# A change to a kernel

A Trainium2 kernel in Tile. Each change is traced through the code before it is run; then its result is given, and at the end why.

## The inputs

From the reference program:

~~~python
D_MODEL = 1024
BATCH = 1
SEQ = 256
DEPTH = 2
A_HEADS = 4
A_KEY_DIM = 128
A_VAL_DIM = 128
A_KEY_WIDTH = A_HEADS * A_KEY_DIM
A_WIDTH = A_HEADS * A_VAL_DIM
HGRN_CHUNK = 64
B_WIDTH = D_MODEL - A_WIDTH
B_BLOCKS = 8
B_BLOCK_DIM = B_WIDTH // B_BLOCKS
B_CONV = 4
RG_C = 8.0
C_HEADS = 16
C_HEAD_DIM = D_MODEL // C_HEADS
Q_BLOCK = 128
D_FF = 2816
FFN_CONV = 3
EPS = 1e-6
N_EVEN = (DEPTH + 1) // 2
N_ODD = DEPTH // 2
EVEN_SIZES = (A_KEY_WIDTH, A_KEY_WIDTH, A_WIDTH, A_WIDTH, B_WIDTH, B_WIDTH)
EVEN_IN = sum(EVEN_SIZES)
ODD_SIZES = (D_MODEL, D_MODEL, D_MODEL, C_HEADS)
ODD_IN = sum(ODD_SIZES)
N_MIXERS = 2
N_EVEN_2 = (DEPTH + 1) // 2
N_ODD_2 = DEPTH // 2
MLA_HEADS = 16
QK_NOPE = 64
QK_ROPE = 32
V_DIM = 64
Q_LORA = 384
KV_LORA = 256
MLA_IN = Q_LORA + KV_LORA + QK_ROPE
ROPE_THETA = 10000.0
NEG_INF = -1e30
S5_GROUP = 16
S5_GROUPS = D_MODEL // S5_GROUP
S5_STATE = 64
DT_MIN = 0.001
DT_MAX = 0.1
N_EXPERTS = 8
TOP_K = 2
D_FF_EXPERT = 3584
def setup_inputs(seed=0):
    out = dict(first_inputs(seed))
    for name, value in second_inputs(seed + 1).items():
        if name != "x":
            out[name + "_2"] = value
    return out
def setup_inputs(seed=0):
    import zlib
    import numpy as np
    out = dict(_drawn_inputs(seed))
    spreads = {}
    factors = {'hgrn_lb_logits': 4.924,
     'rg_ba': 8.0,
     'rg_bx': 8.0,
     'ffn_conv_b': 3.364,
     'mix_norm_2': 2.893,
     'mla_q_norm_2': 8.0,
     'mla_kv_norm_2': 5.224,
     's5_lambda_re_2': 64.0,
     's5_lambda_im_2': 26.824,
     's5_log_dt_2': 39.2,
     's5_b_re_2': 59.384,
     's5_b_im_2': 50.248,
     's5_c_re_2': 29.936,
     's5_c_im_2': 51.24,
     'ffn_norm_2': 3.825}
    for name, (base, spread) in spreads.items():
        noise = np.random.default_rng([zlib.crc32(name.encode()), seed]).standard_normal(out[name].shape)
        drawn = base * np.exp(spread * noise) if base else spread * noise
        out[name] = __import__('jax').numpy.asarray(drawn.astype(out[name].dtype))
    for name, factor in factors.items():
        out[name] = (out[name] * factor).astype(out[name].dtype)
    return out
~~~

## The kernel

This version passes the check below. Parts that the changes do not touch are left out, as marked.

~~~python
import math
from contextlib import ExitStack
import numpy as np
import concourse.bass as bass
import concourse.bacc as _bacc
import concourse.tile as tile
from concourse import mybir
from concourse.bass_utils import run_bass_kernel_spmd
F32 = mybir.dt.float32
F32R = mybir.dt.float32r
BF16 = mybir.dt.bfloat16
I32 = mybir.dt.int32
# ... lines 13 to 17 left out
P = 128
T = 256
D = 1024
KC = D // P
# ... lines 22 to 41 left out
class _Pack:
    def __init__(self):
        self.parts, self.at, self.n = [], {}, 0
# ... lines 45 to 47 left out
        self.at[name] = (self.n, a.shape[1])
# ... lines 49 to 52 left out
def _kpc(w, c):
    k, n = w.shape
    return np.ascontiguousarray(w.reshape(k // P, P, n // c, c).transpose(2, 1, 0, 3))
# ... lines 56 to 68 left out
def layout(I):
    o = {}
    o["xT"] = np.ascontiguousarray(I["x"][0].T.reshape(KC, P, T).transpose(1, 0, 2))
    pk = _Pack()
# ... lines 73 to 96 left out
    pk.add("lre", half(I["s5_lambda_re_2"][0]))
    pk.add("lim", half(I["s5_lambda_im_2"][0]))
    pk.add("ldt", half(np.broadcast_to(I["s5_log_dt_2"][0][:, None], (64, 64))))
    o["pk"] = pk.array()
# ... lines 101 to 114 left out
    o["w_ev"] = _kpc(np.concatenate(order, axis=1), 256)
# ... lines 116 to 122 left out
    o["w_ov"] = _kpc(w[:, 2048:3072], 256)
    o["w_of"] = _kpc(w[:, 3072:], 16)[0]
    o["w_oo"] = _rows(I["odd_w_out"][0], 2)
    w = I["mla_w_in_2"][0]
    o["w_mi"] = _kpc(w[:, :512], 256)
    o["w_mi2"] = _kpc(w[:, 512:], 160)[0]
    w = I["mla_w_uq_2"][0].reshape(384, 16, 96)
    w = np.concatenate(
        [w[:, :, 64:80].reshape(384, 256), w[:, :, 80:].reshape(384, 256), w[:, :, :64].reshape(384, 1024)], axis=1
    )
    o["w_uq"] = _kpc(w, 512)
    w = I["mla_w_ukv_2"][0].reshape(256, 16, 2, 64).transpose(0, 2, 1, 3).reshape(256, 2048)
    o["w_ukv"] = _kpc(w, 1024)
    o["w_mo"] = _rows(I["mla_w_o_2"][0], 2)
    o["w_su"] = _pairs(I["ffn_w_gate_2"][0], I["ffn_w_up_2"][0])
    o["w_sd"] = _rows(I["ffn_w_down_2"][0], 2)
    o["w_s5"] = _kpc(I["s5_w_in_2"][0], 256)
    w = I["s5_w_glu_2"][0]
    o["w_gl"] = _pairs(w[:, :D], w[:, D:])
    bc = np.stack(
# ... lines 143 to 150 left out
    bc = bc.reshape(4, 8, 4, P, 16).transpose(1, 3, 0, 2, 4)
    o["s5bc"] = np.ascontiguousarray(bc.reshape(8, P, 4, 64))
    o["w_rt"] = np.ascontiguousarray(I["moe_w_router_2"][0].reshape(KC, P, 8).transpose(1, 0, 2))
    gu = np.empty((8, 7, 2, 2, P, 4, 512), np.float32)
    for t, n in enumerate(("moe_w_gate_2", "moe_w_up_2")):
        gu[:, :, t] = I[n][0].reshape(8, 2, 4, P, 7, 512).transpose(0, 4, 1, 3, 2, 5)
    o["w_me"] = gu
# ... lines 158 to 163 stand in the diff
        self.pk_at, self.cst_at = pk_at, cst_at
        nc = self.nc
# ... lines 166 to 173 stand in the diff
        self.ps_g = pool("ps_g", 2, space=PSUM)
        self.ps_m = pool("ps_m", 2, space=PSUM)
        self.x = self.big.tile([P, KC, T], F32, tag="x", name="x")
        nc.sync.dma_start(self.x, i["xT"])
        self.pkt = self.cp.tile(list(i["pk"].shape), F32, name="pkt")
        nc.sync.dma_start(self.pkt, i["pk"])
        self.cstt = self.cp.tile(list(i["cst"].shape), F32, name="cstt")
        nc.sync.dma_start(self.cstt, i["cst"])
        self.ident = self.c("ident")
        self.ones = self.cp.tile([P, P], F32, name="ones")
        nc.vector.memset(self.ones, 1.0)
        self.n = 0
        self.identb = self.cp.tile([P, P], BF16, name="identb")
        nc.vector.tensor_copy(self.identb, self.ident)
        self.amask = self.cp.tile([P, P], BF16, name="amask")
        nc.vector.tensor_copy(self.amask, self.c("amask"))
# ... lines 190 to 198 left out
    def tl(self, pool, tag, shape, dt=F32, bufs=None):
        return pool.tile(shape, dt, tag=tag, name=self.nm(tag), bufs=bufs)
    def dump(self, name, ap):
        if name in self.dbg:
            self.nc.sync.dma_start(self.dbg[name], ap)
    def mm(self, out, lhsT, rhs, start, stop):
        self.nc.tensor.matmul(out, lhsT, rhs, start=start, stop=stop)
    def weights(self, view):
        nc = self.nc
# ... lines 208 to 230 stand in the diff
        self.mm(out, ah, bl, False, False)
        self.mm(out, al, bh, False, stop)
    def fm_tile(self, w, x, ms, kc=KC):
        ps = self.tl(self.ps_g, "g", [P, len(ms), T])
        for n, m in enumerate(ms):
            for k in range(kc):
                self.mm3(
                    ps[:, n, :],
                    (m(w[0], k), m(w[1], k)),
                    (x[0][:, k, :], x[1][:, k, :]),
                    k == 0,
                    k == kc - 1,
                )
        return ps
    def split(self, hi, lo, src):
        self.nc.scalar.activation(hi, src, AF.Copy)
        self.nc.vector.tensor_sub(lo, src, hi.bitcast(F32))
    def xpair(self, tag, n=KC):
        hi = self.tl(self.act, "xh", [P, n, T], F32R)
        lo = self.tl(self.act, "xl", [P, n, T], F32R)
        return hi, lo
    def rsqrt(self, src, width, shape):
        nc = self.nc
        v = self.tl(self.tmp, "rs_v", shape)
        nc.vector.tensor_scalar(v, src, 1.0 / width, EPS, op0=ALU.mult, op1=ALU.add)
        y = self.tl(self.tmp, "rs_y", shape)
        s = self.tl(self.tmp, "rs_s", shape, I32)
        nc.vector.tensor_scalar(s, v.bitcast(I32), 1, None, op0=ALU.logical_shift_right)
        nc.vector.tensor_scalar(y.bitcast(I32), s, -1.0, 1597463007.0, op0=ALU.mult, op1=ALU.add)
        t = self.tl(self.tmp, "rs_t", shape)
# ... lines 261 to 271 left out
    def rstd_rows(self, ps, width):
# ... lines 273 to 275 left out
        bc = self.tl(self.ps_m, "m", [P, T])
# ... lines 277 to 282 left out
    def prenorm(self, gain, sums=None):
        nc = self.nc
        if sums is None:
            sums = self.tl(self.ps_m, "m", [P, 2])
# ... lines 287 to 289 left out
        hi, lo = self.xpair("h")
# ... lines 291 to 295 left out
    def postnorm_add(self, acc, gain):
        with self.tc.tile_pool(name="pn", bufs=1) as pn:
            return self.postnorm_add_(pn, acc, gain)
    def postnorm_add_(self, pn, acc, gain):
        nc = self.nc
        sums = self.tl(self.ps_m, "m", [P, 2])
        mg = self.tl(pn, "mg", [P, KC, T])
        for c in range(KC):
            src = acc[c // 2][:, c % 2, :]
# ... lines 305 to 326 left out
    def even_block(self):
        with self.tc.tile_pool(name="ev", bufs=1) as ev:
            acc = self.even_mix(ev)
        return self.postnorm_add(acc, "ng01")
    def even_mix(self, ev, l=0):
        nc = self.nc
        i = self.i
        tmp = self.tmp
        S = [P, 4, T]
# ... lines 336 to 354 left out
        sp = self.tl(tmp, "sp", [P, 4])
# ... lines 356 to 359 left out
        nc.vector.tensor_tensor(sp, sp, z, op=ALU.add)
        nc.vector.tensor_scalar(sp, sp, 8.0, None, op0=ALU.mult)
# ... lines 362 to 372 left out
        for t in range(2):
            ps = fm(t)
            sg = self.tl(ev, "sg2", [P, 2, T], bufs=2)
# ... lines 376 to 406 left out
        for t in range(2):
            ps = fm(4 + t)
            sg = self.tl(ev, "sg2", [P, 2, T], bufs=2)
# ... lines 410 to 435 left out
        th = self.tl(ev, "e4", S, bufs=11)
# ... lines 437 to 440 left out
        nc.vector.tensor_scalar(rc, th, 1.0, None, op0=ALU.add)
        nc.vector.reciprocal(rc, rc)
        nc.vector.tensor_tensor(th, th, rc, op=ALU.mult)
        nc.scalar.activation(th, th, AF.Sqrt, scale=2.0)
        nc.vector.tensor_tensor(ig, ig, xf, op=ALU.mult)
        nc.vector.tensor_tensor(ig, ig, th, op=ALU.mult)
# ... lines 447 to 489 left out
        st = self.tl(ev, "hst", [P, 3, 4, P])
# ... lines 491 to 508 left out
        on = self.tl(ev, "e4", [P, 2, 4, P], bufs=11)
# ... lines 510 to 533 left out
        acc = self.acc_banks()
# ... lines 535 to 550 left out
    def ffn(self, h, w_up, w_down, act, side=()):
        i = self.i
        side = list(side)
        with self.tc.tile_pool(name="ff", bufs=2) as ff:
            acc = self.acc_banks()
            held = {}
            def downs(t):
                w = self.weights(i[w_down][t])
                for kk in range(2):
                    j = 2 * t + kk
                    a = held.pop(j)
                    for m in range(KC):
                        self.mm3(
                            acc[m // 2][:, m % 2, :],
                            tuple(x[:, kk, m * P : (m + 1) * P] for x in w),
                            a,
                            j == 0 and m % 2 == 0,
                            j == NFF - 1 and m % 2 == 1,
                        )
            for j in range(NFF):
                w = self.weights(i[w_up][j])
                ps = self.fm_tile(w, h, [lambda t, k, m=m: t[:, k, m, :] for m in range(2)])
                ge = act(ff, j, ps)
                ah = self.tl(ff, "ah", [P, T], F32R, bufs=4)
                al = self.tl(ff, "al", [P, T], F32R, bufs=4)
                self.split(ah, al, ge)
                held[j] = (ah, al)
                if side and j % 2 == 0:
                    side.pop(0)()
                if j >= 3 and j % 2 == 1:
                    downs((j - 3) // 2)
            downs(NFF // 2 - 1)
        return acc
    def conv_ffn(self, l, sums, side=()):
        nc = self.nc
        def act(ff, j, ps):
            hc = self.tl(ff, "hc", [P, 2, T])
            for m in range(2):
                c = j + NFF * m
                nc.scalar.activation(
                    hc[:, m, :], ps[:, m, :], AF.Identity, bias=self.g("fcb%d" % l, c), scale=self.g("fcw%d2" % l, c)
                )
                for s in (1, 2):
                    nc.vector.scalar_tensor_tensor(
                        hc[:, m, s:],
                        ps[:, m, : T - s],
                        self.g("fcw%d%d" % (l, 2 - s), c),
                        hc[:, m, s:],
                        op0=ALU.mult,
                        op1=ALU.add,
                    )
            ge = self.tl(ff, "ge", [P, T])
            nc.scalar.activation(ge, hc[:, 0, :], AF.Gelu_apprx_tanh)
            nc.vector.tensor_tensor(ge, ge, hc[:, 1, :], op=ALU.mult)
            return ge
# ... lines 606 to 612 stand in the diff
            nc.scalar.activation(ge, ps[:, 0, :], AF.Silu)
# ... lines 614 to 620 stand in the diff
        s2 = self.tl(self.ps_m, "m", [P, 2])
        for c in range(KC):
            nc.vector.tensor_tensor(self.x[:, c, :], self.x[:, c, :], acc[c // 2][:, c % 2, :], op=ALU.add)
            self.sq_sum(s2, self.x[:, c, :], c == 0, c == KC - 1)
        return s2
    def attend(self, ap, qa, ka, vt, kd, hd, po):
        nc = self.nc
        sc = self.tl(self.ps_m, "m", [P, 384])
        q, k = qa[:kd, hd, :], ka[:kd, hd, :]
        self.mm(sc[:, 0:128], q[:, 0:128], k[:, 0:128], True, False)
        self.mm(sc[:, 0:128], self.identb, self.amask, False, True)
        self.mm(sc[:, 128:384], q[:, 128:256], k, True, False)
        self.mm(sc[:, 256:384], self.identb, self.amask, False, True)
        mx = self.tl(ap, "mx", [P, 2])
        nc.vector.reduce_max(mx[:, 0:1], sc[:, 0:128], axis=AX.X)
        nc.vector.reduce_max(mx[:, 1:2], sc[:, 128:384], axis=AX.X)
# ... lines 637 to 645 left out
        pt = self.tl(self.ps_m, "m", [P, 384])
        for b, t in ((0, 0), (1, 1), (2, 1)):
            self.mm(pt[:, b * P : (b + 1) * P], p[:, b * P : (b + 1) * P], dg[:, t, :], True, True)
        pts = self.tl(ap, "pts", [P, 384])
        nc.scalar.activation(pts, pt, AF.Copy)
        r = slice(64 * (hd % 2), 64 * (hd % 2) + 64)
        self.mm(po[r, :], vt[:, 0, hd * 64 : hd * 64 + 64], pts[:, 0:256], True, False)
        self.mm(po[r, 128:256], vt[:, 1, hd * 64 : hd * 64 + 64], pts[:, 256:384], False, True)
# ... lines 654 to 662 left out
    def fox(self, sums):
# ... lines 664 to 666 left out
        with self.tc.tile_pool(name="fx", bufs=2) as ap:
# ... lines 668 to 676 left out
            S = [16, T]
# ... lines 678 to 710 left out
            acc = self.acc_banks()
# ... lines 712 to 725 left out
    def rint_sub(self, out, v, t):
        nc = self.nc
        M = 12582912.0
        nc.vector.tensor_scalar(t, v, M, M, op0=ALU.add, op1=ALU.subtract)
        nc.vector.tensor_tensor(out, v, t, op=ALU.subtract)
    def turns(self, out, ang, shape, hi_terms=4, lo_terms=3):
        nc = self.nc
        mk = lambda n, dt=F32: self.tl(self.tmp, "tn" + n, shape, dt, bufs=1)
        hi, lo, v, t, f = mk("h"), mk("l"), mk("v"), mk("t"), mk("f")
        nc.vector.tensor_scalar(hi.bitcast(I32), ang.bitcast(I32), -4096, None, op0=ALU.bitwise_and)
        nc.vector.tensor_tensor(lo, ang, hi, op=ALU.subtract)
        cs = INV2PI_PARTS
        nc.vector.memset(out, 0.0)
        for src, k in [(hi, c) for c in cs[:hi_terms]] + [(lo, c) for c in cs[:lo_terms]]:
# ... lines 740 to 743 left out
    def sin_cos(self, sn, cs, trn, shape):
        nc = self.nc
        v = self.tl(self.tmp, "tnv", shape, bufs=1)
        t = self.tl(self.tmp, "tnt", shape, bufs=1)
        nc.scalar.activation(sn, trn, AF.Sin, scale=TWO_PI)
        nc.vector.tensor_scalar(v, trn, 0.25, None, op0=ALU.add)
        self.rint_sub(v, v, t)
        nc.scalar.activation(cs, v, AF.Sin, scale=TWO_PI)
    def rope_tables(self):
        nc = self.nc
        tmp = self.tmp
# ... lines 755 to 778 left out
    def rotate(self, ap, n, rows, a, b, oa, ob, scale):
        nc = self.nc
        S = [rows, n, T]
        sn, cs = (t[:rows].rearrange("p (o t) -> p o t", o=1).to_broadcast(S) for t in self.rope)
        t1 = self.tl(ap, "rt1", S, bufs=1)
        t2 = self.tl(ap, "rt2", S, bufs=1)
        nc.vector.scalar_tensor_tensor(t1, a, scale, cs, op0=ALU.mult, op1=ALU.mult)
        nc.vector.scalar_tensor_tensor(t2, b, scale, sn, op0=ALU.mult, op1=ALU.mult)
        nc.vector.tensor_tensor(oa, t1, t2, op=ALU.subtract)
        nc.vector.scalar_tensor_tensor(t1, b, scale, cs, op0=ALU.mult, op1=ALU.mult)
        nc.vector.scalar_tensor_tensor(t2, a, scale, sn, op0=ALU.mult, op1=ALU.mult)
        nc.vector.tensor_tensor(ob, t1, t2, op=ALU.add)
    def mla(self, sums):
# ... lines 792 to 795 left out
        with self.tc.tile_pool(name="ml", bufs=2) as ap:
# ... lines 797 to 803 left out
            def lat(ps, m):
                if m < 3:
                    self.sq_sum(sq, ps, m == 0, m == 2)
                    nc.scalar.activation(cg[:, m, :], ps, AF.Copy, scale=self.g("qn", m))
                else:
                    self.sq_sum(skv, ps, m == 3, m == 4)
                    nc.scalar.activation(cg[:, m, :], ps, AF.Copy, scale=self.g("kvn", m - 3))
            for t in range(2):
                w = self.weights(i["w_mi"][t])
                ps = self.fm_tile(w, h, [lambda t, k, m=m: t[:, k, m * P : (m + 1) * P] for m in range(2)])
                for m in range(2):
                    lat(ps[:, m, :], 2 * t + m)
            w = self.weights(i["w_mi2"])
            ps = self.fm_tile(w, h, [lambda t, k: t[:, k, 0:P]])
            lat(ps[:, 0, :], 4)
            kp = self.tl(self.ps_g, "g", [32, T])
            for k in range(KC):
                self.mm3(kp, tuple(a[:, k, P:160] for a in w), tuple(a[:, k, :] for a in h), k == 0, k == KC - 1)
            kps = self.tl(ap, "kps", [32, T], bufs=1)
            nc.vector.tensor_copy(kps, kp)
            kd1 = self.tc.dram_tile([32, T], F32, name="kpe1")
# ... lines 825 to 829 left out
            kd2 = self.tc.dram_tile([16, 2, T], F32, name="kpe2")
            nc.sync.dma_start(kd2, kro)
            for b in range(2):
                nc.sync.dma_start(
                    ka[64 + 16 * b : 80 + 16 * b],
                    kd2[:, b, :].rearrange("r (o t) -> r o t", o=1).to_broadcast([16, 16, T]),
                )
            for sums_, m0, n, wid in ((sq, 0, 3, 384), (skv, 3, 2, 256)):
                rb = self.rstd_rows(sums_, wid)
                S = [P, n, T]
                hh = cg[:, m0 : m0 + n, :]
                nc.vector.tensor_tensor(hh, hh, rb.rearrange("p (o t) -> p o t", o=1).to_broadcast(S), op=ALU.mult)
                self.split(c[0][:, m0 : m0 + n, :], c[1][:, m0 : m0 + n, :], hh)
            w = self.weights(i["w_uq"][0])
            ms = lambda r: [lambda t, k, m=m: t[:, k, m * P : (m + 1) * P] for m in r]
            pa = self.fm_tile(w, c, ms((0, 1)), 3)
            pb = self.fm_tile(w, c, ms((2, 3)), 3)
            ab = self.tl(ap, "cg", [P, 2, 2, T], bufs=2)
            nc.scalar.activation(ab[:, 0], pa, AF.Copy)
            nc.scalar.activation(ab[:, 1], pb, AF.Copy)
            ro = self.tl(ap, "cg", [P, 2, 2, T], bufs=2)
            for a in range(2):
                x = slice(a, a + 1)
                self.rotate(ap, 1, P, ab[:, 0, x], ab[:, 1, x], ro[:, 0, x], ro[:, 1, x], scale)
            qd = self.tc.dram_tile([P, 2, 2, T], F32, name="qpe")
            nc.sync.dma_start(qd, ro)
            for b in range(2):
                for a in range(2):
                    nc.sync.dma_start(
                        qa[64 + 16 * b : 80 + 16 * b, 8 * a : 8 * a + 8, :],
                        qd[:, b, a, :].rearrange("(h r) t -> r h t", r=16),
                    )
            ckv = tuple(t[:, 3:5, :] for t in c)
            w = self.weights(i["w_ukv"][1])
            for n in range(2):
                for tt in range(2):
                    ps = self.tl(self.ps_g, "g", [P, 512])
                    for k in range(2):
                        self.mm3(
                            ps,
                            tuple(a[:, k, tt * P : (tt + 1) * P] for a in ckv),
                            tuple(a[:, k, n * 512 : (n + 1) * 512] for a in w),
                            k == 0,
                            k == 1,
                        )
                    nc.vector.tensor_copy(vt[:, tt, n * 512 : (n + 1) * 512], ps)
            o = self.xpair("att")
            acc = self.acc_banks()
            wk = self.weights(i["w_ukv"][0])
            for t in range(4):
                if t % 2 == 0:
                    wq = self.weights(i["w_uq"][1 + t // 2])
                pq = self.fm_tile(wq, c, ms((2 * t % 4, 2 * t % 4 + 1)), 3)
                pk = self.fm_tile(wk, ckv, ms((2 * t, 2 * t + 1)), 2)
                for m in range(2):
                    for b in range(2):
                        hd = 4 * t + 2 * m + b
                        nc.scalar.activation(qa[0:64, hd, :], pq[64 * b : 64 * b + 64, m, :], AF.Copy, scale=scale)
                        nc.vector.tensor_copy(ka[0:64, hd, :], pk[64 * b : 64 * b + 64, m, :])
            for j in range(KC):
                self.attend_pair(ap, qa, ka, vt, 96, j, o)
                if j % 2 == 1:
                    self.out_proj(acc, "w_mo", o, j // 2)
        return self.plain_add(acc)
    def acc_exp(self, out, v, shape):
        nc = self.nc
        mk = lambda n, dt=F32: self.tl(self.tmp, "ex" + n, shape, dt, bufs=1)
        n, r, t, p = mk("n"), mk("r"), mk("t"), mk("p", I32)
# ... lines 898 to 900 left out
        nc.vector.tensor_scalar(n, n, M, None, op0=ALU.subtract)
# ... lines 902 to 909 left out
    def cmul(self, outr, outi, ar, ai, br, bi, shape, pool, conj=False):
        nc = self.nc
        t1 = self.tl(pool, "cm1", shape)
        t2 = self.tl(pool, "cm2", shape)
        nc.vector.tensor_tensor(t1, ar, br, op=ALU.mult)
        nc.vector.tensor_tensor(t2, ai, bi, op=ALU.mult)
        nc.vector.tensor_tensor(outr, t1, t2, op=ALU.add if conj else ALU.subtract)
        t3 = self.tl(pool, "cm1", shape)
        t4 = self.tl(pool, "cm2", shape)
        nc.vector.tensor_tensor(t3, ai, br, op=ALU.mult)
        nc.vector.tensor_tensor(t4, ar, bi, op=ALU.mult)
        nc.vector.tensor_tensor(outi, t3, t4, op=ALU.subtract if conj else ALU.add)
    def s5_coeffs(self):
        nc = self.nc
        S = [P, 32]
        mk = lambda n: self.tl(self.tmp, "s5" + n, S, bufs=1)
# ... lines 926 to 931 stand in the diff
        nc.vector.tensor_tensor(v, lr, dt, op=ALU.mult)
        self.acc_exp(mag, v, S)
        nc.vector.tensor_tensor(v, li, dt, op=ALU.mult)
        self.turns(th, v, S)
        self.sin_cos(sc[:, 0, :], sc[:, 1, :], th, S)
        a = self.apow
        nc.vector.tensor_tensor(a[:, 0, 0, :], mag, sc[:, 1, :], op=ALU.mult)
        nc.vector.tensor_tensor(a[:, 0, 1, :], mag, sc[:, 0, :], op=ALU.mult)
        for k in range(3):
            x = (a[:, k, 0, :], a[:, k, 1, :])
            self.cmul(a[:, k + 1, 0, :], a[:, k + 1, 1, :], *x, *x, S, self.tmp)
        den, am = mk("den"), mk("am")
        nc.vector.tensor_tensor(den, lr, lr, op=ALU.mult)
        nc.vector.tensor_tensor(v, li, li, op=ALU.mult)
        nc.vector.tensor_tensor(den, den, v, op=ALU.add)
        nc.vector.reciprocal(den, den)
        nc.vector.tensor_scalar(am, a[:, 0, 0, :], 1.0, None, op0=ALU.subtract)
# ... lines 949 to 962 stand in the diff
        bc = self.tl(pool, "bc", [P, 4, 4, 16])
        nc.gpsimd.dma_start(bc.rearrange("p a j h -> p a (j h)"), self.i["s5bc"][c])
        def co(t, n, parts=slice(0, P)):
            rows = parts.stop - parts.start
            return t[parts, j].rearrange("p (j o) -> p j o", o=1).to_broadcast([rows, 4, n])
# ... lines 968 to 970 left out
        self.cmul(
            gr[:, :, 7, :], gi[:, :, 7, :], co(self.gam[:, 0, :], 16), co(self.gam[:, 1, :], 16), bc[:, 0], bc[:, 1], [P, 4, 16], pool
# ... lines 973 to 975 left out
        for ri, t in ((0, gr), (1, gi)):
            for b in range(2):
                r = slice(64 * b, 64 * b + 64)
                nc.gpsimd.tensor_copy(bd[r, ri, :, b, :], t[r, :, 7, :])
        for k, (dst, src) in enumerate(((slice(6, 7), slice(7, 8)), (slice(4, 6), slice(6, 8)), (slice(0, 4), slice(4, 8)))):
            n = 16 << k
            self.cmul(
# ... lines 983 to 986 left out
                fl(gr[:, :, src, :]),
                fl(gi[:, :, src, :]),
# ... lines 989 to 993 left out
        nc.gpsimd.tensor_copy(hr[:, :, 0, :], bc[:, 2])
        nc.gpsimd.tensor_scalar(hn[:, :, 0, :], bc[:, 3], -1.0, None, op0=ALU.mult)
        for k, dst, src in ((0, slice(1, 2), slice(0, 1)), (1, slice(2, 4), slice(0, 2)), (2, slice(4, 8), slice(0, 4)), (3, slice(8, 9), slice(0, 1))):
            n = 16 * (dst.stop - dst.start)
            self.cmul(
                fl(hr[:, :, dst, :]),
                fl(hn[:, :, dst, :]),
                fl(hr[:, :, src, :]),
                fl(hn[:, :, src, :]),
# ... lines 1003 to 1008 left out
        ps = self.tl(self.ps_m, "m", [P, P])
        for jj in range(4):
            r = slice(32 * jj, 32 * jj + 32)
            self.mm(ps[r, :], bd[:, 0, jj].rearrange("p a b -> p (a b)"), hr[:, jj, 0:8, :].rearrange("p a b -> p (a b)"), True, False)
            self.mm(ps[r, :], bd[:, 1, jj].rearrange("p a b -> p (a b)"), hn[:, jj, 0:8, :].rearrange("p a b -> p (a b)"), False, True)
        nc.scalar.activation(self.kk[:, c, :], ps, AF.Copy)
        ets = self.tl(pool, "ets", [P, 4, 2, P])
        for q in range(2):
            ps = self.tl(self.ps_m, "m", [P, 2, 2, P])
            for jj in range(2):
                for ri, t in ((0, gr), (1, gi)):
                    nc.tensor.transpose(ps[:, jj, ri, :], t[:, 2 * q + jj].rearrange("p a b -> p (a b)"), self.ident)
            nc.scalar.activation(ets[:, 2 * q : 2 * q + 2], ps, AF.Copy)
        nc.gpsimd.dma_start(self.et[c], ets)
        nc.gpsimd.dma_start(self.fd[c][:, 0], hr[:, :, 1:9, :].rearrange("p j k h -> p j (k h)"))
        nc.gpsimd.dma_start(self.fd[c][:, 1], hn[:, :, 1:9, :].rearrange("p j k h -> p j (k h)"))
    def s5(self, sums):
        nc = self.nc
        i = self.i
# ... lines 1028 to 1046 stand in the diff
                        U[16 * s : 16 * s + 16],
# ... lines 1048 to 1073 stand in the diff
                    W,
                    self.kk[:, c, :].rearrange("p (k x o) -> p k x o", k=8, x=1).to_broadcast([P, 8, 8, 16]),
                    self.c("gmask").rearrange("p (x g o) -> p x g o", x=1, g=8).to_broadcast([P, 8, 8, 16]),
                    op=ALU.mult,
                )
                W = W.rearrange("p k g o -> p k (g o)")
                nc.vector.scalar_tensor_tensor(
                    W[:, 0, :], self.ident, self.g("s5d", c), W[:, 0, :], op0=ALU.mult, op1=ALU.add
                )
                uc = u[:, c].rearrange("p s n -> p (s n)")
                if c % 2 == 0:
# ... lines 1085 to 1135 stand in the diff
                ps = self.fm_tile(w, (yh, yl), [lambda t, k, m=m: t[:, k, m, :] for m in range(2)])
                sg = self.tl(sp, "sg", [P, T])
                nc.scalar.activation(sg, ps[:, 1, :], AF.Sigmoid)
                nc.vector.tensor_tensor(sg, sg, ps[:, 0, :], op=ALU.mult)
                nc.vector.tensor_tensor(self.x[:, j, :], self.x[:, j, :], sg, op=ALU.add)
                self.sq_sum(s2, self.x[:, j, :], j == 0, j == KC - 1)
        return s2
    def route(self, mp, sums):
        nc = self.nc
        rb = self.rstd_rows(sums, D)
        h = self.tl(mp, "y", [P, KC, T], bufs=1)
        wr = self.tl(mp, "wr", [P, KC, 8], bufs=1)
        nc.sync.dma_start(wr, self.i["w_rt"])
        for c in range(KC):
            nc.vector.scalar_tensor_tensor(h[:, c, :], self.x[:, c, :], self.g("ffnn1", c), rb, op0=ALU.mult, op1=ALU.mult)
        lg = self.tl(mp, "lg", [P, 2, 8], bufs=1)
        ps = self.tl(self.ps_g, "g", [P, 2, 8])
        for t in range(2):
            for c in range(KC):
                self.mm(ps[:, t, :], h[:, c, t * P : (t + 1) * P], wr[:, c, :], c == 0, c == KC - 1)
# ... lines 1156 to 1159 left out
        for t in range(2):
            for q in range(2):
                for src in (h, self.x):
                    ps = self.tl(self.ps_g, "g", [P, 4, P])
                    for c in range(4):
                        nc.tensor.transpose(ps[:, c, :], src[:, 4 * q + c, t * P : (t + 1) * P], self.ident)
                    fl = ps.rearrange("p a b -> p (a b)")
                    sl = slice(512 * q, 512 * q + 512)
                    if src is h:
# ... lines 1169 to 1171 left out
        S = [P, 2, 8]
        mk = lambda n, s=S: self.tl(mp, "rt" + n, s, bufs=1)
        eq, oh1, oh2, lg2 = mk("eq"), mk("o1"), mk("o2"), mk("l2")
        m, ix = mk("m", [P, 2, 2]), mk("ix", [P, 2, 1])
# ... lines 1176 to 1197 left out
        ps = self.tl(self.ps_g, "g", [P, 3, 8])
# ... lines 1199 to 1219 left out
        for part, src in enumerate((hh, hl)):
# ... lines 1221 to 1232 left out
        ps = self.tl(self.ps_m, "m", [P, 3, P])
# ... lines 1234 to 1242 left out
    def expert_ffn(self, mp, e, xg, hooks):
        nc = self.nc
        i = self.i
        py = [self.tl(self.ps_g, "g", [P, 512]) for _ in range(2)]
# ... lines 1247 to 1261 left out
        for c in range(7):
# ... lines 1263 to 1286 left out
            th = self.tl(mp, "th", [P, 4, P], F32R)
# ... lines 1288 to 1310 left out
    def experts(self, mp, base, r):
# ... lines 1312 to 1314 left out
        for e in range(8):
# ... lines 1316 to 1319 left out
            if e < 7:
                hooks[4] = lambda e=e: nxt.append(self.expert_gather(mp, e + 1, base, r))
            py = self.expert_ffn(mp, e, g[0], hooks)
            pend = (self.expert_gate(mp, py, g[2]), g[1])
# ... lines 1324 to 1326 left out
    def moe(self, sums, out):
        nc = self.nc
        with self.tc.tile_pool(name="moe", bufs=2) as mp:
            r = self.route(mp, sums)
# ... lines 1331 to 1336 left out
            nc.sync.dma_start(fg, self.i["fng"].to_broadcast([P, D]))
# ... lines 1338 to 1343 left out
                nc.vector.scalar_tensor_tensor(xo[:, t, :], xo[:, t, :], rr[:, t : t + 1], fg, op0=ALU.mult, op1=ALU.mult)
            nc.sync.dma_start(out.rearrange("(t p) d -> p t d", p=P), xo)
def dense(n, tc, upto):
    s = n.even_block()
# ... lines 1348 to 1355 stand in the diff
    s = n.fox(s)
# ... lines 1357 to 1363 stand in the diff
    s = n.mla(s)
# ... lines 1365 to 1375 stand in the diff
    with ExitStack() as ctx:
        n = Net(ctx, tc, i, out, pk_at, cst_at, dbg or {})
        with tc.tile_pool(name="act", bufs=2) as n.act:
            s = dense(n, tc, upto)
        if upto >= 7:
            n.moe(s, out)
def kernel(**I):
    I = {k: np.asarray(v) for k, v in I.items()}
    arrays, pk_at, cst_at = layout(I)
    nc = _bacc.Bacc("TRN2", target_bir_lowering=False, num_devices=1)
    ins = {
        k: nc.dram_tensor(k, list(v.shape), mybir.dt.from_np(v.dtype), kind="ExternalInput").ap() for k, v in arrays.items()
# ... lines 1388 to 1395 left out
~~~

## The check

Each version is built for the chip and then run in the instruction-level simulator with its race detector on. The run must end, and the outputs must be finite and agree with the reference within bounds. A version can fail by a data race, a semaphore race, a deadlock, NaN or inf, wrong values, a read of memory that it has not written, or a refusal by the build. The simulator fills memory that was never written with NaN and refuses most reads of bytes that still belong to an earlier tile. Tile gives a tile its slot at its first write; tiles of one tag take their slots in the order in which the code first writes them, while other ready work may be reordered; a deadlock over slots is found when the kernel is built.

## Change 1, to the kernel above

~~~diff
--- before.py
+++ after.py
@@ -158,6 +158,12 @@
     o["w_md"] = np.ascontiguousarray(I["moe_w_down_2"][0].reshape(8, 14, 2, P, D).transpose(0, 1, 3, 2, 4))
     o["fng"] = I["final_norm_2"].reshape(1, D)
     return o, pk.at, cst.at
+class _Pieces:
+    def __init__(self, tiles, per):
+        self.tiles, self.per = tiles, per
+    def __getitem__(self, ix):
+        p, k, *rest = ix
+        return self.tiles[k // self.per][(p, k % self.per, *rest)]
 class Net:
     def __init__(self, ctx, tc, i, out, pk_at, cst_at, dbg):
         self.tc, self.nc, self.i, self.out, self.dbg = tc, tc.nc, i, out, dbg
@@ -166,8 +172,8 @@
         pool = lambda name, bufs, **k: ctx.enter_context(tc.tile_pool(name=name, bufs=bufs, **k))
         self.cp = pool("cp", 1)
         self.raw = pool("raw", 3)
-        self.whi = pool("whi", 3)
-        self.wlo = pool("wlo", 3)
+        self.whi = pool("whi", 4)
+        self.wlo = pool("wlo", 4)
         self.big = pool("big", 1)
         self.tmp = pool("tmp", 2)
         self.ps_acc = pool("ps_acc", 4, space=PSUM)
@@ -208,23 +214,27 @@
         shape = list(view.shape)
         n = int(np.prod(shape[1:]))
         raw = self.tl(self.raw, "raw", [P, n])
-        hi = self.tl(self.whi, "hi", [P, n], F32R)
-        lo = self.tl(self.wlo, "lo", [P, n], F32R)
         flat = view
         if len(shape) == 3:
             flat = view.rearrange("p a b -> p (a b)")
         elif len(shape) == 4:
             flat = view.rearrange("p a b c -> p (a b c)")
         nc.sync.dma_start(raw, flat)
-        nc.scalar.activation(hi, raw, AF.Copy)
-        nc.vector.tensor_sub(lo, raw, hi.bitcast(F32))
-        if len(shape) == 3:
-            f = lambda t: t.rearrange("p (a b) -> p a b", a=shape[1])
-        elif len(shape) == 4:
-            f = lambda t: t.rearrange("p (a b c) -> p a b c", a=shape[1], b=shape[2])
-        else:
-            f = lambda t: t
-        return f(hi), f(lo)
+        pieces = min(d for d in range(1, shape[1] + 1) if shape[1] % d == 0 and n // d <= 1024)
+        his, los = [], []
+        m, per = n // pieces, shape[1] // pieces
+        for q in range(pieces):
+            src = raw[:, q * m : (q + 1) * m]
+            hi = self.tl(self.whi, "hi", [P, m], F32R)
+            lo = self.tl(self.wlo, "lo", [P, m], F32R)
+            self.split(hi, lo, src)
+            for out, t in ((his, hi), (los, lo)):
+                if len(shape) == 4:
+                    t = t.rearrange("p (a b c) -> p a b c", a=per, b=shape[2])
+                else:
+                    t = t.rearrange("p (a b) -> p a b", a=per)
+                out.append(t)
+        return _Pieces(his, per), _Pieces(los, per)
     def mm3(self, out, a, b, start, stop):
         (ah, al), (bh, bl) = a, b
         self.mm(out, ah, bh, start, False)
@@ -606,7 +616,7 @@
         h = self.prenorm("ng%d2" % l, sums)
         acc = self.ffn(h, "w_fu%d" % l, "w_fd%d" % l, act, side)
         return self.postnorm_add(acc, "ng%d3" % l)
-    def swiglu(self, sums):
+    def swiglu(self, sums, side=()):
         nc = self.nc
         def act(ff, j, ps):
             ge = self.tl(ff, "ge", [P, T])
@@ -614,7 +624,7 @@
             nc.vector.tensor_tensor(ge, ge, ps[:, 1, :], op=ALU.mult)
             return ge
         h = self.prenorm("ffnn0", sums)
-        acc = self.ffn(h, "w_su", "w_sd", act)
+        acc = self.ffn(h, "w_su", "w_sd", act, side)
         return self.plain_add(acc)
     def plain_add(self, acc):
         nc = self.nc
@@ -926,6 +936,8 @@
         self.apow = self.cp.tile([P, 4, 2, 32], F32, name="apow")
         self.gam = self.cp.tile([P, 2, 32], F32, name="gam")
         self.kk = self.cp.tile([P, 8, P], F32, name="kk")
+        self.mag = self.cp.tile([P, 32], F32, name="mag")
+        self.turn = self.cp.tile([P, 32], F32, name="turn")
         lr, li = self.g("lre"), self.g("lim")
         dt, v, th, sc, mag = mk("dt"), mk("v"), mk("th"), self.tl(self.tmp, "s5sc", [P, 2, 32], bufs=1), mk("mag")
         self.acc_exp(dt, self.g("ldt"), S)
@@ -949,14 +961,49 @@
         self.cmul(self.gam[:, 0, :], self.gam[:, 1, :], am, a[:, 0, 1, :], lr, li, S, self.tmp, conj=True)
         for k in range(2):
             nc.vector.tensor_tensor(self.gam[:, k, :], self.gam[:, k, :], den, op=ALU.mult)
-        self.na8 = self.cp.tile([P, 2, 32], F32, name="na8")
-        nc.vector.tensor_scalar(self.na8[:, 0, :], a[:, 3, 1, :], -1.0, None, op0=ALU.mult)
-        nc.vector.tensor_copy(self.na8[:, 1, :], a[:, 3, 1, :])
-        self.ar8 = self.cp.tile([P, 2, 32], F32, name="ar8")
-        for k in range(2):
-            nc.vector.tensor_copy(self.ar8[:, k, :], a[:, 3, 0, :])
+        nc.vector.tensor_copy(self.mag, mag)
+        nc.vector.tensor_copy(self.turn, th)
         self.et = self.tc.dram_tile([8, P, 4, 2, P], F32, name="s5et")
         self.fd = self.tc.dram_tile([8, P, 2, 4, P], F32, name="s5fd")
+    def s5_tables(self, pool, work):
+        nc = self.nc
+        S = [P, 32]
+        mk = lambda n: self.tl(self.tmp, "s5" + n, S, bufs=1)
+        self.cosn = self.tl(pool, "cosn", [P, 32, 32], bufs=1)
+        self.sinn = self.tl(pool, "sinn", [P, 2, 32, 32], bufs=1)
+        self.rho = self.tl(pool, "rho", [P, 32, 32], bufs=1)
+        v, t = mk("v"), mk("th")
+        for k in range(3):
+            m = self.mag if k == 0 else v
+            nc.vector.tensor_tensor(v, m, m, op=ALU.mult)
+        nc.vector.tensor_copy(self.rho, v.rearrange("p (j o) -> p j o", o=1).to_broadcast([P, 32, 32]))
+        nc.vector.memset(self.rho[:, :, 0:1], 0.0)
+        nc.vector.tensor_scalar(v, self.turn, 8.0, None, op0=ALU.mult)
+        self.rint_sub(v, v, t)
+        C, Sn = self.cosn, self.sinn[:, 0]
+        nc.vector.memset(C[:, :, 0:1], 1.0)
+        nc.vector.memset(Sn[:, :, 0:1], 0.0)
+        ph = self.tl(self.tmp, "s5ph", [P, 2, 32], bufs=2)
+        self.sin_cos(ph[:, 1, :], ph[:, 0, :], v, S)
+        bc = lambda a, m: a.rearrange("p (j o) -> p j o", o=1).to_broadcast([P, 32, m])
+        for k in range(5):
+            m = 1 << k
+            self.cmul(
+                C[:, :, m : 2 * m],
+                Sn[:, :, m : 2 * m],
+                bc(ph[:, 0, :], m),
+                bc(ph[:, 1, :], m),
+                C[:, :, 0:m],
+                Sn[:, :, 0:m],
+                [P, 32, m],
+                work,
+            )
+            if k < 4:
+                p2 = self.tl(self.tmp, "s5ph", [P, 2, 32], bufs=2)
+                x = (ph[:, 0, :], ph[:, 1, :])
+                self.cmul(p2[:, 0, :], p2[:, 1, :], *x, *x, S, self.tmp)
+                ph = p2
+        nc.vector.tensor_scalar(self.sinn[:, 1], Sn, -1.0, None, op0=ALU.mult)
     def s5_unit(self, pool, c):
         nc = self.nc
         j = slice(4 * c, 4 * c + 4)
@@ -1028,19 +1075,16 @@
         h = self.prenorm("mixn1", sums)
         with self.tc.tile_pool(name="s5", bufs=2) as sp:
             u = self.tl(sp, "u", [P, KC, 8, 32], bufs=1)
-            e = self.tl(sp, "e", [P, 2, 32, 32], bufs=1)
-            X = self.tl(sp, "X", [P, 2, 32, 32], bufs=1)
             ud = self.tc.dram_tile([KC, P, 8, 32], F32, name="s5u")
-            yd = self.tc.dram_tile([2, P, 32, 32], F32, name="s5y")
+            yd = self.tc.dram_tile([4, P, 16, 32], F32, name="s5y")
             yh, yl = self.xpair("y")
             pcs = []
-            def project(f):
-                for t in (2 * f, 2 * f + 1):
-                    w = self.weights(i["w_s5"][t])
-                    ps = self.fm_tile(w, h, [lambda t, k, m=m: t[:, k, m * P : (m + 1) * P] for m in range(2)])
-                    nc.scalar.activation(u[:, 2 * t : 2 * t + 2], ps.rearrange("p m (n s) -> p m s n", s=8), AF.Copy)
-                U = self.tl(sp, "U", [P, 32, 32], bufs=1)
-                cs = slice(4 * f, 4 * f + 4)
+            def project(t):
+                w = self.weights(i["w_s5"][t])
+                ps = self.fm_tile(w, h, [lambda t, k, m=m: t[:, k, m * P : (m + 1) * P] for m in range(2)])
+                cs = slice(2 * t, 2 * t + 2)
+                nc.scalar.activation(u[:, cs], ps.rearrange("p m (n s) -> p m s n", s=8), AF.Copy)
+                U = self.tl(sp, "U", [P, 16, 32])
                 nc.sync.dma_start(ud[cs].rearrange("c p s n -> p c s n"), u[:, cs])
                 for s in range(8):
                     nc.sync.dma_start(
@@ -1048,26 +1092,43 @@
                         ud[cs, :, s, :].rearrange("c (g h) n -> h (c g) n", h=16),
                     )
                 return U
-            def drive(f, U):
-                for c in range(4 * f, 4 * f + 4):
+            def recur(t, U):
+                pe = self.tl(self.ps_m, "m", [P, 2, 8, 32])
+                for m in range(2):
                     et = self.tl(sp, "et", [P, 4, 2, P])
-                    nc.sync.dma_start(et, self.et[c])
-                    pe = self.tl(self.ps_m, "m", [P, 2, 4, 32])
+                    nc.sync.dma_start(et, self.et[2 * t + m])
                     for g in range(8):
                         r = slice(64 * (g % 2), 64 * (g % 2) + 64)
                         for ri in range(2):
-                            self.mm(pe[r, ri, g // 2, :], et[:, g // 2, ri, r], U[:, 8 * (c - 4 * f) + g, :], True, True)
-                    nc.vector.tensor_copy(e[:, :, 4 * c : 4 * c + 4, :], pe)
-            def recur(f):
-                js = slice(16 * f, 16 * f + 16)
-                nc.vector.memset(X[:, :, js, 0], 0.0)
-                for n in range(31):
-                    t1 = self.tl(sp, "xt1", [P, 2, 16])
-                    t2 = self.tl(sp, "xt2", [P, 2, 16])
-                    nc.vector.tensor_tensor(t1, self.ar8[:, :, js], X[:, :, js, n], op=ALU.mult)
-                    nc.vector.tensor_tensor(t2, self.na8[:, :, js], X[:, ::-1, js, n], op=ALU.mult)
-                    nc.vector.tensor_tensor(t1, t1, e[:, :, js, n], op=ALU.add)
-                    nc.vector.tensor_tensor(X[:, :, js, n + 1], t1, t2, op=ALU.add)
+                            self.mm(pe[r, ri, 4 * m + g // 2, :], et[:, g // 2, ri, r], U[:, 8 * m + g, :], True, True)
+                js = slice(8 * t, 8 * t + 8)
+                S = [P, 2, 8, 32]
+                S1 = [P, 2, 8, 31]
+                cs = self.cosn[:, js].rearrange("p (o j) n -> p o j n", o=1).to_broadcast(S)
+                sn = self.sinn[:, :, js]
+                t1 = self.tl(sp, "xt1", S)
+                t2 = self.tl(sp, "xt2", S, bufs=1)
+                z = self.tl(sp, "xz", S, bufs=1)
+                nc.vector.tensor_tensor(t1[:, :, :, 1:], pe[:, :, :, 0:31], cs[:, :, :, 1:], op=ALU.mult)
+                nc.vector.tensor_tensor(t2[:, :, :, 1:], pe[:, ::-1, :, 0:31], sn[:, :, :, 1:], op=ALU.mult)
+                nc.vector.memset(t1[:, :, :, 0:1], 0.0)
+                nc.vector.tensor_tensor(t1[:, :, :, 1:], t1[:, :, :, 1:], t2[:, :, :, 1:], op=ALU.add)
+                for ri in range(2):
+                    nc.vector.tensor_tensor_scan(
+                        z[:, ri].rearrange("p j n -> p (j n)"),
+                        self.rho[:, js].rearrange("p j n -> p (j n)"),
+                        t1[:, ri].rearrange("p j n -> p (j n)"),
+                        0.0,
+                        op0=ALU.mult,
+                        op1=ALU.add,
+                    )
+                t3 = self.tl(sp, "xt1", S)
+                t4 = self.tl(sp, "xt2", S, bufs=1)
+                X = self.tl(sp, "X", S)
+                nc.vector.tensor_tensor(t3, z, cs, op=ALU.mult)
+                nc.vector.tensor_tensor(t4, z[:, ::-1], sn, op=ALU.mult)
+                nc.vector.tensor_tensor(X, t3, t4, op=ALU.subtract)
+                return X
             def inner(c):
                 W = self.tl(sp, "W", [P, 8, 8, 16])
                 nc.vector.tensor_tensor(
@@ -1085,51 +1146,55 @@
                     pcs.append(self.tl(self.ps_acc, "acc", [P, 2, T]))
                 for k in range(8):
                     self.mm(pcs[-1][:, c % 2, 32 * k :], W[:, k], uc[:, : T - 32 * k], k == 0, k == 7)
-            def outer(f):
-                ys = self.tl(sp, "ys", [P, 32, 32], bufs=1)
-                yv = ys.rearrange("p (c j b) n -> p c j b n", c=4, b=2)
-                for c in range(4):
+            def outer(t, X):
+                ys = self.tl(sp, "ys", [P, 16, 32])
+                yv = ys.rearrange("p (c j b) n -> p c j b n", c=2, b=2)
+                for c in range(2):
                     fw = self.tl(sp, "fw", [P, 2, 4, P])
-                    nc.sync.dma_start(fw, self.fd[4 * f + c])
+                    nc.sync.dma_start(fw, self.fd[2 * t + c])
                     py = [self.tl(self.ps_m, "m", [P, 4, 32]) for _ in range(2)]
                     for jj in range(4):
                         for ri in range(2):
                             for b in range(2):
                                 r = slice(64 * b, 64 * b + 64)
-                                self.mm(
-                                    py[b][:, jj, :], fw[r, ri, jj, :], X[r, ri, 16 * f + 4 * c + jj, :], ri == 0, ri == 1
-                                )
+                                self.mm(py[b][:, jj, :], fw[r, ri, jj, :], X[r, ri, 4 * c + jj, :], ri == 0, ri == 1)
                     for b in range(2):
                         nc.scalar.activation(yv[:, c, :, b, :], py[b], AF.Copy)
-                nc.sync.dma_start(yd[f], ys)
-                yi = self.tl(sp, "yi", [P, 4, 8, 32], bufs=1)
-                src = yd[f].rearrange("(t o) (c g) n -> g o c t n", o=16, g=8)
+                nc.sync.dma_start(yd[t], ys)
+                yi = self.tl(sp, "yi", [P, 2, 8, 32])
+                src = yd[t].rearrange("(t o) (c g) n -> g o c t n", o=16, g=8)
                 for g in range(8):
                     nc.sync.dma_start(yi[16 * g : 16 * g + 16], src[g])
                 return yi
             def finish(f, yi):
-                for c in range(4 * f, 4 * f + 4):
-                    yc = yi[:, c - 4 * f].rearrange("p t n -> p (t n)")
+                for c in range(2 * f, 2 * f + 2):
+                    yc = yi[:, c - 2 * f].rearrange("p t n -> p (t n)")
                     nc.vector.tensor_tensor(yc, yc, pcs[c // 2][:, c % 2, :], op=ALU.add)
-                    yg = self.tl(sp, "yg", [P, T])
+                    yg = self.tl(sp, "sg", [P, T])
                     nc.scalar.activation(
                         yg.rearrange("p (n s) -> p n s", s=8), yc.rearrange("p (s n) -> p n s", s=8), AF.Gelu_apprx_tanh
                     )
                     self.split(yh[:, c, :], yl[:, c, :], yg)
-            U0 = project(0)
-            U1 = project(1)
-            drive(0, U0)
-            recur(0)
-            drive(1, U1)
-            for c in range(4):
+            Us, Xs, ys = {}, {}, {}
+            for t in range(4):
+                Us[t] = project(t)
+                if t >= 2:
+                    Xs[t - 2] = recur(t - 2, Us[t - 2])
+                if t >= 3:
+                    ys[t - 3] = outer(t - 3, Xs[t - 3])
+            for c in range(KC):
                 inner(c)
-            recur(1)
-            y0 = outer(0)
-            for c in range(4, 8):
-                inner(c)
-            finish(0, y0)
-            y1 = outer(1)
-            finish(1, y1)
+                if c == 1:
+                    Xs[2] = recur(2, Us[2])
+                    ys[1] = outer(1, Xs[1])
+                    finish(0, ys[0])
+                if c == 4:
+                    Xs[3] = recur(3, Us[3])
+                    ys[2] = outer(2, Xs[2])
+                    finish(1, ys[1])
+            ys[3] = outer(3, Xs[3])
+            finish(2, ys[2])
+            finish(3, ys[3])
             s2 = self.tl(self.ps_acc, "acc", [P, 2])
             for j in range(KC):
                 w = self.weights(i["w_gl"][j])
@@ -1348,8 +1413,7 @@
     n.dump("xa0", n.x)
     if upto < 1:
         return
-    with tc.tile_pool(name="s5p", bufs=1) as sp:
-        s = n.conv_ffn(0, s, [n.rope_tables, n.s5_coeffs] + [lambda c=c: n.s5_unit(sp, c) for c in range(8)])
+    s = n.conv_ffn(0, s)
     n.dump("xb0", n.x)
     if upto < 2:
         return
@@ -1357,7 +1421,7 @@
     n.dump("xa1", n.x)
     if upto < 3:
         return
-    s = n.conv_ffn(1, s)
+    s = n.conv_ffn(1, s, [n.rope_tables, n.s5_coeffs])
     n.dump("xb1", n.x)
     if upto < 4:
         return
@@ -1365,11 +1429,13 @@
     n.dump("xc0", n.x)
     if upto < 5:
         return
-    s = n.swiglu(s)
-    n.dump("xd0", n.x)
-    if upto < 6:
-        return
-    s = n.s5(s)
+    with tc.tile_pool(name="s5t", bufs=2) as st:
+        with tc.tile_pool(name="s5p", bufs=1) as sp:
+            s = n.swiglu(s, [lambda c=c: n.s5_unit(sp, c) for c in range(8)] + [lambda: n.s5_tables(st, sp)])
+        n.dump("xd0", n.x)
+        if upto < 6:
+            return
+        s = n.s5(s)
     n.dump("xc1", n.x)
     return s
 def build(tc, i, out, pk_at, cst_at, dbg=None, upto=99):
~~~

### Trace

1. The hunks, in diff order.
 - `_Pieces`: index wrapper; picks tile `k // per`, row `k % per`.
 - `whi`, `wlo`: 3 slots become 4.
 - `weights`: tags "hi" and "lo" now get several tiles of at most 1024 floats per call.
 - `swiglu`: takes `side`, passes it to `ffn`.
 - `s5_coeffs`: new `mag`, `turn` tiles; `na8`, `ar8` removed.
 - `s5_tables`: new `cosn`, `sinn`, `rho`, tag "s5ph".
 - `s5`: four quarter projections; `recur` by rotation and `tensor_tensor_scan`; `outer` and `finish` by quarter; `yd` of `[4, P, 16, 32]`.
 - `dense`: coefficients move to the second `conv_ffn`, units and tables to `swiglu`, under pools `s5t` and `s5p`.

2. `_Pieces` indexing. The callers shown use forms such as `t[:, k, m * P : (m + 1) * P]`, `t[:, k, m, :]`, `x[:, kk, ...]` and `a[:, k, P:160]`. Each has an integer second index, so `p, k, *rest = ix` unpacks, and `m(w[0], k)` receives a `_Pieces`. For `[P, 8, 256]`, n = 2048, pieces = 2, per = 4: k = 0 gives tile 0 row 0, k = 3 tile 0 row 3, k = 7 tile 1 row 3. Each piece q is cut from `raw[:, q * m : (q + 1) * m]`, m = 1024, the same rows. The map is right. Callers in lines left out cannot be checked.

3. `split` inside `weights`: `hi` by `activation(hi, src, AF.Copy)`, `lo` by `tensor_sub(lo, src, hi.bitcast(F32))`. These are the two removed instructions on a slice, so the values agree.

4. How many pieces does each call take, and how many stay live? `pieces` is the least divisor of `shape[1]` with n // d <= 1024.
 - `w_ev`, `w_s5`, `w_mi`: `[P, 8, 256]`, 2 pieces.
 - `w_su`: 2048 floats per partition by its use, 2 pieces.
 - `_rows(..., 2)` weights, used as `x[:, kk, m * P : ...]` over two kk: 2 pieces.
 - `w_mi2`: `[P, 8, 160]`, n = 1280, 2 pieces of 640.
 - `w_of`: `[P, 8, 16]`, 1 piece.
 - `w_ukv`: `_kpc(w, 1024)` on 256 rows, `[P, 2, 1024]`, 2 pieces of 1024.
 - `w_uq`: `_kpc(w, 512)` on 384 rows, `[P, 3, 512]`, n = 1536. d = 1 gives 1536, too large; d = 2 does not divide 3; d = 3 gives 512. So 3 pieces.
 Most sites consume one weight before the next is needed: at most 2 of 4 slots are required. `ffn` reads `w_up` in `fm_tile`, then `downs` loads its own 2; 4 suffice.

5. Which site keeps two weights live? In `mla`: `wk = self.weights(i["w_ukv"][0])` stands before `for t in range(4)`, and `pk = self.fm_tile(wk, ckv, ms((2 * t, 2 * t + 1)), 2)` reads both of its pieces (k = 0, 1; per = 1) in every trip, t = 3 included. `wq = self.weights(i["w_uq"][1 + t // 2])` comes inside, at t = 0 and t = 2, and `pq` reads it with kc = 3, one piece per k.
 Tag "hi", in writing order: wk0, wk1, wq0, wq1, wq2. That is five tiles on four slots. Formerly it was wk and wq, two of three slots.

6. Can wq2 get a slot at t = 0? Earlier holders (`w_ukv[1]`'s two, `w_uq[0]`'s three) are released once the `vt` matmuls and `pa`, `pb` are done, so all four slots come free. wk0, wk1, wq0, wq1 are written first, since tiles of one tag are first written in code order, and fill the four. wq2 then needs the release of one of them.
 - wk0 and wk1: released after their last readers, `pk` at t = 3.
 - wq0 and wq1: released after `pq` of t = 1, since one `wq` serves t = 0 and t = 1.
 The matmul of `pq` at t = 0 for m = 0, k = 2 reads wq2 and cannot run before it is written.

7. Could other ready work be moved ahead to free a slot? Releasing wk0 needs `pk` of t = 3. Its output is a tile of tag "g" in `ps_g`, two slots, first written in code order: pq0, pk0, pq1, pk1, and so on. pq0 can be started (k = 0, 1) and holds one slot until its copies to `qa`, which wait for its k = 2 matmul. pk0 can take the other and finish; then pq1 starts in that slot and stops at its own k = 2, needing wq2 also. Both `ps_g` slots are then held by tiles waiting for wq2, so pk1 has no slot and pk3 is never reached. Releasing wq0 needs pq1 for m = 1, k = 0; even if pq1's k = 0 and k = 1 reads were all hoisted, does that free wq0?

8. On that last question: within pq0, m = 0 runs k = 0, 1, 2 and then m = 1 runs k = 0, 1, 2, into one tile with one bank's accumulation order. The m = 1, k = 0 matmul carries `start` on the bank that holds m = 0's open sums (`[P, 2, 256]` F32 is 2 KiB, one bank). The Trainium skill's PSUM page says a first matmul clears the written-bits of the whole bank, so m = 1 cannot legally be moved ahead of m = 0's k = 2, and matmuls writing one bank are kept in code order. So wq0's reader at m = 1 stays behind wq2, and wq0 and wq1 are never released. The circle is closed: wq2 waits for a slot, every slot waits for readers behind wq2.

9. `s5_tables` and `side`. `[units] * 8 + [tables]` is 9 entries; `ffn` pops one at even j, and `NFF` is 22 from `D_FF` / 128 (its line is not printed), giving 11 even j for the 9 pops. `self.mag`, `self.turn` are written in `s5_coeffs`, popped second in `conv_ffn(1)`, before any unit. `cosn[..., 0:1]` is set to 1 and doubling k = 4 fills 16 to 32, so every entry is written. `t1[:, :, :, 0]` gets its memset; `rho[..., 0:1]` = 0 restarts the scan per group.

10. `recur`: `pe` is `[P, 2, 8, 32]` F32, 2 KiB, one bank; each `tensor_tensor` takes one PSUM input and one SBUF input. `rho`, `t1`, `z` begin at partition 0. `pcs` in `inner`: c = 1 precedes `finish(0, ...)`, which uses `pcs[0]`; c = 4 precedes `finish(1, ...)`, using `pcs[1]` with c = 2, 3. These hold.

11. Space: the 4-slot pools take 16 KiB each against 24, freeing 16 KiB, while `s5t` adds 4 + 8 + 4 = 16 KiB during `swiglu` and `s5`; `e`, `X` leave 16 KiB. The total cannot be formed from the printed lines, but growth is small.

12. Weighing: the slot circle in `mla` follows from constant shapes and holds on every schedule; steps 9 to 11 show no competing fault. It is to be expected that the build reports a deadlock over tag "hi" (and likewise "lo") at the first `w_uq` load in the head loop.

Verdict before the run: it deadlocks (chance of passing: 4 in 100).

### Result

The version deadlocked.

~~~text
DeadlockException: Deadlock detected!
Tile hi_1300_8777 (needed by I-8779, InstActivation from kernel.py::256) is waiting for a slot of tag 'hi' of pool 'whi' (bufs=4); all of that tag's slots are held by hi_1291_8759, hi_1293_8763, hi_1296_8769, hi_1298_8773.
Tile g_1305_8840 (needed by I-8841, InstMatmult from kernel.py::211) is waiting for a slot of tag 'g' of pool 'ps_g' (bufs=2); all of that tag's slots are held by g_1302_8781, g_1304_8821.
Tile raw_1382_9225 (needed by I-9226, InstDMACopy from kernel.py::222) is waiting for a slot of tag 'raw' of pool 'raw' (bufs=3); all of that tag's slots are held by raw_1295_8767, raw_1306_8861, raw_1347_9061.
If the tiles on a line above must be live at the same time, raise bufs= for their tag or give some of them another tag.
  line 1456, in kernel: with tile.TileContext(nc) as tc:
~~~

## Trying a fix

Steps 4 to 8 found it: `hi_1300_8777` is wq2, its four holders wk0, wk1, wq0 and wq1, and `g_1305_8840` is pq1 behind pq0 and pk0. Full 1024-float pieces with a shorter last one cut `w_uq` into two, so four slots suffice without more space.

~~~diff
--- before.py
+++ after.py
@@ -221,9 +221,11 @@
             flat = view.rearrange("p a b c -> p (a b c)")
         nc.sync.dma_start(raw, flat)
-        pieces = min(d for d in range(1, shape[1] + 1) if shape[1] % d == 0 and n // d <= 1024)
         his, los = [], []
-        m, per = n // pieces, shape[1] // pieces
-        for q in range(pieces):
-            src = raw[:, q * m : (q + 1) * m]
+        row = n // shape[1]
+        per = min(shape[1], 1024 // row)
+        for q in range(0, shape[1], per):
+            rows = min(per, shape[1] - q)
+            m = rows * row
+            src = raw[:, q * row : q * row + m]
             hi = self.tl(self.whi, "hi", [P, m], F32R)
             lo = self.tl(self.wlo, "lo", [P, m], F32R)
@@ -231,7 +233,7 @@
             for out, t in ((his, hi), (los, lo)):
                 if len(shape) == 4:
-                    t = t.rearrange("p (a b c) -> p a b c", a=per, b=shape[2])
+                    t = t.rearrange("p (a b c) -> p a b c", a=rows, b=shape[2])
                 else:
-                    t = t.rearrange("p (a b) -> p a b", a=per)
+                    t = t.rearrange("p (a b) -> p a b", a=rows)
                 out.append(t)
         return _Pieces(his, per), _Pieces(los, per)
~~~

`w_uq` becomes pieces of 1024 and 512 floats, so k = 2 is row 0 of the second. The head loop then holds two `wk` and two `wq` tiles, and the next `wq` waits only for `pq` at t = 1. `w_mi2` becomes 960 and 320 floats, inside the same slots. No pool grows. What remains is a fault in the new `s5` that the deadlock hid, or a left-out caller; neither looks likely. Chance of passing: 80 in 100.

The patched version passed the check.

The patched version passed in the simulator and was not run on a chip. The run confirms the cure: two `wk` and two `wq` tiles fit four slots; nothing of the change is given up. The uneven cut of `w_mi2` was not tested alone. False in the cause: "`g_1305_8840` is pq1 behind pq0 and pk0". By order of names it is pk1; `g_1302_8781` and `g_1304_8821` are pq0 and pq1.

## Why change 1 failed

The deciding rule, from the message, is that tiles of one tag that must be live together need as many slots. In the original kernel each weight was one tile whatever its size, so `wk` and `wq` took two of three slots in the head loop. The cut made the count depend on the divisors of `shape[1]`, and 3 rows of 512 floats allowed only three pieces.

On a chip. The build stops while the instructions are being ordered, so no program exists and nothing reaches a chip.

The trace in hindsight. The forecast was right, and steps 5 to 8 decided it. False: step 10, "each `tensor_tensor` takes one PSUM input and one SBUF input": of six in `recur`, two read `pe`; the other four take SBUF only. False: step 11, "`e`, `X` leave 16 KiB": a new `X` of 2 KiB with two buffers returns 4 KiB, and the larger `xt1`, `xt2` and `xz` take 8 KiB that the step leaves out. Not borne out: step 12, "(and likewise "lo")": of the two weight tags the message names only `hi`, since the `lo` of the stalled piece is written after its `hi`. Step 8's "kept in code order" is an inference about the builder; the result agrees. Step 4 rested on `_rows`, left out. The pass of the patched version bears out that the space suffices and that no competing fault stood in the code of steps 9 to 11, as far as the check can tell.

To carry over. When a change cuts one tile into several under the same tag, count at each call the pieces that must be live together, including a weight held across a loop beside one loaded in it, against `bufs`.
